# A change to a kernel

A Trainium2 kernel in raw Bass. Each change is traced through the code before it is run; then its result is given, and at the end why.

## The inputs

From the reference program:

~~~python
D_MODEL = 1024
BATCH = 1
SEQ = 256
DEPTH = 2
CHUNK = 64
Q_BLOCK = 128
EPS = 1e-6
NEG_INF = -1e30
GM_WIDTH = 512
GM_GROUPS = 4
GM_CH = GM_WIDTH // GM_GROUPS
GM_SPAN = 128
MLA_HEADS = 4
MLA_Q_RANK = 256
MLA_KV_RANK = 128
MLA_NOPE = 128
MLA_ROPE = 64
MLA_V = 128
ROPE_THETA = 10000.0
DIFF_HEADS = 4
DIFF_HEAD = 64
DIFF_V = 2 * DIFF_HEAD
REL_BUCKETS = 32
REL_MAX_DIST = 128
N_BRANCH = 3
BRANCH_WIDTH = 512
FFN_DENSE = 2816
N_EXPERTS = 8
TOP_K = 2
FFN_EXPERT = 3584
N_DENSE = (DEPTH + 1) // 2
N_MOE = DEPTH // 2
A_COLS = 2 * GM_WIDTH
C_Q_COLS = DIFF_HEADS * 2 * DIFF_HEAD
C_K_COLS = DIFF_HEADS * 2 * DIFF_HEAD
C_V_COLS = DIFF_HEADS * DIFF_V
IN_SIZES = (A_COLS, MLA_Q_RANK, MLA_KV_RANK, MLA_ROPE, C_Q_COLS, C_K_COLS, C_V_COLS)
IN_SPLITS = tuple(int(v) for v in np.cumsum(IN_SIZES)[:-1])
IN_WIDTH = int(sum(IN_SIZES))
kernel_name = 'hybrid_gmlp_mla_diffattn_moe_encoder'
~~~

The reference program's inputs, by name, type and shape:

~~~text
x: float32 [1, 256, 1024]
g_mix: float32 [2, 1024]
w_in: float32 [2, 1024, 3008]
gm_ln_g: float32 [2, 512]
gm_ln_b: float32 [2, 512]
gm_w_s: float32 [2, 4, 128, 128]
gm_b_s: float32 [2, 4, 128]
mla_g_cq: float32 [2, 256]
mla_g_ckv: float32 [2, 128]
mla_w_uq: float32 [2, 256, 768]
mla_w_ukv: float32 [2, 128, 1024]
diff_lq1: float32 [2, 64]
diff_lk1: float32 [2, 64]
diff_lq2: float32 [2, 64]
diff_lk2: float32 [2, 64]
diff_g_sub: float32 [2, 128]
rel_bias: float32 [32, 4]
w_gate: float32 [2, 3, 1024, 1024]
b_gate: float32 [2, 3, 1024]
w_branch: float32 [2, 3, 512, 1024]
w_o: float32 [2, 1024, 1024]
g_ffn: float32 [2, 1024]
ffn_w1: float32 [1, 1024, 2816]
ffn_w3: float32 [1, 1024, 2816]
ffn_w2: float32 [1, 2816, 1024]
moe_router: float32 [1, 1024, 8]
moe_w1: float32 [1, 8, 1024, 3584]
moe_w3: float32 [1, 8, 1024, 3584]
moe_w2: float32 [1, 8, 3584, 1024]
g_final: float32 [1024]
~~~

## The kernel

This version passes the check below. Parts that the changes do not touch are left out, as marked.

~~~python
import math
from contextlib import ExitStack
import concourse.bass as bass
from concourse import mybir
F32 = mybir.dt.float32
F32R = mybir.dt.float32r
I32 = mybir.dt.int32
ALU = mybir.AluOpType
ACT = mybir.ActivationFunctionType
AX = mybir.AxisListType
P = 128
TOKENS, D, DEPTH = 256, 1024, 2
NB = TOKENS // P
KD = D // P
# ... lines 15 to 17 left out
HEADS = 4
GM = 512
QR, KVR, NOPE, ROPE, VD = 256, 128, 128, 64, 128
HD = 64
QC = NOPE + ROPE
CW = QR + KVR + ROPE
FD, FE, NE = 2816, 3584, 8
# ... lines 25 to 28 left out
COLS = 32
TILES = P // COLS
SLOT = P
NM = NE + 1
EXTRA = 4
SLOTS = NE + EXTRA
PLAN = "LWLWLW"
LIGHT, CAP = PLAN.count("L"), 64
RANKED = NE - 1
# ... lines 38 to 43 left out
def wides_before(s):
    return PLAN[:s].count("W") if isinstance(s, int) else s - LIGHT
# ... lines 46 to 48 left out
PAIR = 1024
def pair_width(p):
    return min(PAIR, FE - PAIR * p)
def pair_units(p):
    return pair_width(p) // 256
ORDER = [(p, m, q) for p, m in ((0, 0), (0, 1), (1, 0), (1, 1), (0, 2), (2, 0), (2, 1), (1, 2), (3, 0), (3, 1), (2, 2), (3, 2))
# ... lines 55 to 60 stand in the diff
TAKEN = [14, 14, 23, 23, 35, 35, 40]
SPREAD = [31, 33]
SPREAD_ADDED = [33, 35]
# ... lines 64 to 68 left out
RING, EHI, EHI_WORK = 14, 4, 3
HI_OF = [n % 4 if n < 36 else (n - 36) % 3 for n in range(UNITS)]
# ... lines 71 to 78 left out
R_FFN = R_MIX + DEPTH * KD
# ... lines 80 to 83 left out
ROWS = R_BS + DEPTH * 4
G_ROUTE = R_FFN + KD
# ... lines 86 to 88 left out
T_LOW = T_IOTA + SLOT + 1
# ... lines 90 to 97 left out
MIX_UNITS = 34
G_DQ, G_DK, G_C, G_DV, G_V, G_U = range(6)
G_GATES = [6, 7, 8, 9, 10, 13]
G_BRS = [11, 12, 14, 15, 16, 17]
# ... lines 102 to 104 left out
RAW, HI = 4, 3
FSTEPS = -(-FD // 512)
FFN_UNITS = 6 * FSTEPS
LAYER0_UNITS = MIX_UNITS + FFN_UNITS
def group_units(g):
    if g >= G_O:
        return [MIX_UNITS - 4 + g - G_O, MIX_UNITS - 2 + g - G_O]
    first = sum(1 if i in G_BRS else 2 for i in range(g))
    return [first] if g in G_BRS else [first, first + 1]
def last_unit(g):
    return group_units(g)[-1]
# ... lines 116 to 125 left out
USES = (
# ... lines 127 to 129 left out
def nth_use(key):
    at = [k for k, _ in USES].index(key)
    bank = USES[at][1]
    return bank, sum(b == bank for _, b in USES[:at + 1])
def lambda_init(layer):
    return 0.8 - 0.6 * math.exp(-0.3 * layer)
def encoder(nc, ins, out):
    ctx = ExitStack()
    with ctx:
        arena_bytes = 211456
        base = -(-nc.sbuf_base // 512) * 512 + 1024
        ctx.enter_context(nc.sbuf_tensor("arena", [P, arena_bytes // 4], F32))
        def at(name, offset, shape, dtype=F32):
            size = 4
            for n in shape[1:]:
                size *= n
            assert offset + size <= arena_bytes, name
            return nc.alloc_sbuf_tensor_at(name, shape, dtype, offset=base + offset)
# ... lines 148 to 155 left out
        X = keep("X", [P, NB, D])
        over_xn = place[0]
        xn = keep("xn", [P, NB, D])
        over_h = place[0]
# ... lines 160 to 166 left out
        pcol = keep("pcol", [P, ROWS])
# ... lines 168 to 176 left out
        nrs = keep("nrs", [P, 5, NB])
# ... lines 178 to 183 left out
        def w(name, offset, shape, dtype=F32):
            return at(name, work + offset, shape, dtype)
# ... lines 186 to 244 left out
        fsil = w("fsil", o, [P, 4, TOKENS])
        fh = w("fh", o + 4096, [P, 4, TOKENS])
        fhi = [w(f"fhi{i}", o + 8192 + 8192 * i, [P, 4, TOKENS], F32R) for i in range(2)]
# ... lines 248 to 272 stand in the diff
        o += 12288
        yhi = at("yhi", over_h + 8192, [SLOT, D], F32R)
        ysb = at("ysb", over_h + 8192, [SLOT, 512])
        hid = at("hid", over_h + 12288, [SLOT, PAIR])
        eahi = at("eahi", over_mask, [P, 8, SLOT], F32R)
        ea32 = at("ea32", over_mask, [P, 8, CAP])
        Gm = at("Gm", over_mask + 4096, [P, NB, SLOT])
        Gg = at("Gg", over_mask + 5120, [P, NB, SLOT])
        GT = at("GT", over_mask + 6144, [SLOT, NB, P], F32R)
        GT32 = at("GT32", over_mask + 6144, [SLOT, NB, P])
        xs = xn[:, 0, :]
        place[0] = work + o
        lgT = at("lgT", over_h + 8192, [P, TOKENS])
        lg = keep("lg", [P, NB, NE])
        rank = keep("rank", [P, NB, NE])
        sel = keep("sel", [P, NB, NE])
        ex = keep("ex", [P, NB, NE])
        lmax = keep("lmax", [P, NB])
# ... lines 291 to 313 left out
        ones = keep("ones", [P, P])
# ... lines 315 to 317 left out
        he32 = keep("he32", [P, KD, CAP])
        big = [ctx.enter_context(nc.psum_tensor(f"big{i}", [P, 2, 512], F32)) for i in range(2)]
        small = ctx.enter_context(nc.psum_tensor("small", [P, 4, 512], F32))
        def sem(name):
            return ctx.enter_context(nc.semaphore(name))
# ... lines 323 to 335 left out
        raw_in = [sem(f"raw_in{i}") for i in range(RAW)]
# ... lines 337 to 340 left out
        unit_done = sem("unit_done")
        filled = [sem(f"filled{i}") for i in range(4)]
        freed = [sem(f"freed{i}") for i in range(4)]
# ... lines 344 to 385 left out
        br_read = [sem(f"br_read{i}") for i in range(2)]
        merged_ready = sem("merged_ready")
# ... lines 388 to 392 left out
        fhi_ready = sem("fhi_ready")
        flo_ready = sem("flo_ready")
        router_in = sem("router_in")
# ... lines 396 to 412 stand in the diff
        eunit_done = sem("eunit_done")
        picked_ready = sem("picked_ready")
        xn_ready = [sem(f"xn_ready{b}") for b in range(NB)]
# ... lines 416 to 419 left out
        xs_in = sem("xs_in")
        light_turned = sem("light_turned")
# ... lines 422 to 427 stand in the diff
        ahi_ready = sem("ahi_ready")
        alo_ready = sem("alo_ready")
# ... lines 430 to 447 left out
        skew = nc.dram_tensor("skew", [P, HEADS * (2 * TOKENS - 1)], F32, kind="Internal")
# ... lines 449 to 452 left out
        def mixer_unit(l, u):
            g = next(g for g in range(MIX_GROUPS) if u in group_units(g))
            j = group_units(g).index(u)
            if g < 6:
                c0 = (DQ0, DK0, C0, DV0, V0, U0)[g]
                cols = CW if g == G_C else 512
                src = w_in[l, 512 * j:512 * j + 512, c0:c0 + cols]
            elif g in G_GATES:
                n, half = divmod(G_GATES.index(g), 2)
                src = w_gate[l, n, 512 * j:512 * j + 512, 512 * half:512 * half + 512]
            elif g in G_BRS:
                n, half = divmod(G_BRS.index(g), 2)
                src = w_branch[l, n, :, 512 * half:512 * half + 512]
            else:
                half = g - G_O
                src = w_o[l, 512 * j:512 * j + 512, 512 * half:512 * half + 512]
# ... lines 469 to 471 left out
        def ffn_unit(f, m):
            wd = ffn_width(f)
            if m < 4:
                src = ins["ffn_w1" if m < 2 else "ffn_w3"]
                src = src[0, 512 * (m % 2):512 * (m % 2) + 512, 512 * f:512 * f + wd]
            else:
                src = ins["ffn_w2"][0, 512 * f:512 * f + wd, 512 * (m - 4):512 * (m - 4) + 512]
            return src.rearrange("(k p) n -> p k n", p=P)
# ... lines 480 to 483 left out
            if f:
                units += [(ffn_unit(f - 1, m), ffn_width(f - 1) // P, 512) for m in (4, 5)]
# ... lines 486 to 491 stand in the diff
        def hidden_tiles(p):
            if p == PAIRS - 1:
# ... lines 494 to 508 left out
        def group_end(l, g):
            return l * LAYER0_UNITS + last_unit(g) + 1
        def bc(ap, axis, shape):
            return ap.unsqueeze(axis).to_broadcast(shape)
        block = ctx.enter_context(nc.Block())
        @block.sync
        def _(sp):
            for b in range(NB):
                sp.dma_start(X[:, b, :], ins["x"][0, b * P:(b + 1) * P, :]).then_inc(x_in[b], 16)
            for u in range(NU):
                src, kt, cols = units[u]
                if u == 3:
                    sp.dma_start(tab[:, P:T_W], ins["table"][:, P:T_W]).then_inc(tab_in, 16)
                if u >= RAW:
                    sp.wait_ge(unit_done, u - RAW + 1)
                if u == 0:
                    sp.dma_start(raw[0][:, 0:2, :], src[:, 0:2, :]).then_inc(first_in, 16)
# ... lines 526 to 544 stand in the diff
                e = sp.value_load(metai[0:1, bass.ds(s, 1)], min_val=0, max_val=NE - 1)
                load_expert(s, e)
            sp.wait_ge(he_ready, 2 * last + 2)
            row = ins["g_final"].rearrange("(a d) -> a d", a=1).to_broadcast([P, D])
            sp.dma_start(gfin[:, :], row).then_inc(fin_in, 16)
            for b in range(NB):
                sp.wait_ge(x_ready, 12 + 2 * b + 2)
                sp.dma_start(out[0, b * P:(b + 1) * P, 512:1024], xn[:, b, 512:1024]).then_inc(out_done, 16)
            sp.wait_ge(out_done, 16 * 2 * NB)
        @block.gpsimd
        def _(pool):
            pool.dma_start(rb[:, :], ins["rel_bias"]).then_inc(rel_in, 16)
            pool.dma_start(onehot[:, :], ins["onehot"]).then_inc(rel_in, 16)
# ... lines 558 to 569 left out
            def middle_weights(l):
# ... lines 571 to 574 left out
                pool.dma_start(wuq[:, :, :], ins["mla_w_uq"][l].rearrange("(k p) n -> p k n", p=P)).then_inc(mix_in, 16)
                pool.dma_start(wukv[:, :], ins["mla_w_ukv"][l]).then_inc(mix_in, 16)
                pool.dma_start(wsT[0:CHUNK, :, :], ins["spatial"][l, 0:CHUNK]).then_inc(mix_in, 16)
                pool.dma_start(wsT[CHUNK:P, :, CHUNK:P], ins["spatial"][l, CHUNK:P, :, CHUNK:P]).then_inc(mix_in, 16)
            pool.wait_ge(raw_in[1], 16)
            for i, name in enumerate(("diff_lq1", "diff_lk1", "diff_lq2", "diff_lk2")):
                src = ins[name].rearrange("(a l) d -> a (l d)", a=1).to_broadcast([P, DEPTH * HD])
                pool.dma_start(lqk[:, i, :], src).then_inc(lqk_in, 16)
            pool.dma_start(rt[:, :, :], ins["router"].rearrange("(k p) e -> p k e", p=P)).then_inc(router_in, 16)
# ... lines 584 to 591 left out
            for b, (c, keys) in enumerate(((0, P), (P, TOKENS))):
                src = bass.AP(skew, TOKENS - 1 - b * P, [[skew_row - 1, P], [width, HEADS], [1, keys]])
                pool.dma_start(bmask[:, :, c:c + keys], src).then_inc(bias_in, 16)
# ... lines 595 to 633 left out
        def _(act):
# ... lines 635 to 696 left out
            def mixer(l):
# ... lines 698 to 773 left out
                for j in range(2):
                    bank, n = nth_use((l, f"AV{j}"))
                    act.wait_ge(freed[bank], n)
# ... lines 777 to 799 left out
            def dense():
                norm(1, R_FFN, MIX_UNITS)
                for f in range(FSTEPS):
# ... lines 803 to 809 left out
                    act.activation(fhi[f % 2][:, 0:nt, :], fh[:, 0:nt, :], ACT.Copy).then_inc(fhi_ready, 1)
                split_to(LAYER0_UNITS)
            act.dma_start(tab[:, T_ID:T_ID + P], ins["table"][:, T_ID:T_ID + P]).then_inc(ident_in, 16)
            act.dma_start(pcol[:, :], ins["columns"]).then_inc(cols_in, 16)
            act.wait_ge(eps_ready, 1)
            mixer(0)
# ... lines 816 to 824 stand in the diff
                    act.wait_ge(eunit_done, UNITS * (s - 1) + before)
                if n == 0:
                    act.activation(ehi[0][:, 0:1024], eraw[0][:, 0:1024], ACT.Copy).then_inc(ehi_begun, 1)
                    act.activation(ehi[0][:, 1024:2048], eraw[0][:, 1024:2048], ACT.Copy).then_inc(ehi_ready, 1)
                    return
                act.activation(ehi[HI_OF[n]][:, :], eraw[n % RING][:, :], ACT.Copy).then_inc(ehi_ready, 1)
            def gathered(s, i):
                act.wait_ge(gather_done, 2 * s + i + 1)
                for k in range(4):
                    c = G_ROUTE + 4 * i + k
                    a = act.activation(hehi[:, 4 * i + k, :], gather_place(i, k), ACT.Copy, scale=pcol[:, c:c + 1])
                a.then_inc(hehi_ready, 1)
            def outputs(s):
                act.wait_ge(gcol_ready, s + 1)
                act.wait_ge(eunit_done, UNITS * s + UNITS)
                if not (isinstance(s, int) and s == 0):
                    act.wait_ge(gather_done, 2 * s + 4)
                if is_light(s):
                    act.activation(yhi[:, 0:512], small[:, 0, :], ACT.Copy, scale=gcol[:, 0:1]).then_inc(yhi_ready, 1)
                else:
                    act.activation(yhi[:, :], flat2(small[:, 0:2, :]), ACT.Copy, scale=gcol[:, 0:1]).then_inc(yhi_ready, 1)
# ... lines 846 to 851 left out
            def turned(s, t):
                act.wait_ge(hid_turned, HE * wides_before(s) + t + 1)
                hi, _ = turn_tiles(t)
                act.activation(hi.rearrange("p a n -> p (a n)"), small[:, turn_bank(t), :], ACT.Copy).then_inc(ahi_ready, 1)
            def slot(s):
                for n in range(UNITS):
# ... lines 858 to 860 left out
                    for p in range(PAIRS):
                        if n == unit_end(p, 0) + 4:
                            act.wait_ge(eunit_done, UNITS * s + unit_end(p, 0) + 1)
# ... lines 864 to 870 left out
                    if n in HE_TAKEN and not is_light(s + 1):
                        act.wait_ge(eunit_done, UNITS * s + unit_end(PAIRS - 1, 1) + 1)
# ... lines 873 to 875 left out
            def light_slot(s, i, final=False):
                for n in range(UNITS):
                    if n == 3 and i:
                        outputs(s - 1)
                    for p in range(PAIRS):
                        if n == unit_end(p, 0):
                            act.wait_ge(eunit_done, UNITS * s + n + 1)
# ... lines 883 to 886 left out
                        if n == TURNS[2 * p]:
                            act.wait_ge(light_turned, PAIRS * i + p + 1)
                            tiles = light_width(p) // P
                            src = small[:, turn_bank(2 * p), 0:2 * tiles * CAP].rearrange("p (j h t) -> p j h t", j=tiles, h=2)
                            dst = light_tiles(p)[:, 0:2 * tiles, :].rearrange("p (h j) t -> p j h t", h=2)
                            act.activation(dst, src, ACT.Copy).then_inc(light_taken, 1)
                    if n in HE_TAKEN and not final:
                        act.wait_ge(eunit_done, UNITS * s + unit_end(PAIRS - 1, 1) + 1)
# ... lines 895 to 897 left out
                    elif n == GATES_TAKEN:
                        act.wait_ge(gt_done, s + 1)
                        act.wait_ge(final_spread, 2)
                        act.activation(flat2(GT32[:, :, :]), small[:, 2, 0:NB * P], ACT.Copy).then_inc(gt_ready, 1)
# ... lines 902 to 906 left out
            def tokens_taken(b, ks, turned):
                act.wait_ge(norm_turned, 12 + turned)
                for k in ks:
                    act.activation(hT[:, k, P * b:P * b + P], turned_place(b, k), ACT.Copy,
                                   scale=pcol[:, G_ROUTE + k:G_ROUTE + k + 1]).then_inc(xt_act, 1)
# ... lines 912 to 914 left out
            tokens_taken(1, range(4), 3)
            squares(1, 0)
            tokens_taken(1, (5, 7), 4)
# ... lines 918 to 927 stand in the diff
            for s in range(LOOP):
                if is_light(s):
                    light_slot(s, lights_before(s))
# ... lines 931 to 937 left out
            act.wait_ge(eunit_done, UNITS * last + UNITS)
            act.activation(ysb[:, :], small[:, 0, :], ACT.Copy).then_inc(y_half, 1)
# ... lines 940 to 958 left out
        def _(dve):
            steps = [0]
            def own(ins):
                steps[0] += 1
                ins.then_inc(dve_step, 1)
# ... lines 964 to 973 left out
            def turned_lo(n, gain, half):
                for k in range(4 * half, 4 * half + 4):
                    if k % 2 == 0:
                        dve.wait_ge(norm_hi, KD * n + k + 2)
# ... lines 978 to 1280 left out
            def dense():
                norm(1, R_FFN, MIX_UNITS)
                scale_taken(1)
                for f in range(FSTEPS):
# ... lines 1285 to 1288 left out
                    dve.wait_ge(unit_done, b + 2)
                    dve.tensor_tensor(fsil[:, 0:nt, :], flat2(big[0][:, :, :])[:, 0:n].rearrange("p (t n) -> p t n", t=nt),
                                      bc(rsb, 1, [P, nt, TOKENS]), ALU.mult).then_inc(fz_ready, 1)
                    split_to(b + 5)
                    dve.wait_ge(unit_done, b + 4)
# ... lines 1294 to 1301 left out
                for half in range(2):
                    for b in range(NB):
                        if b == 0:
                            dve.wait_ge(first_block, 2 + half + 1)
                        else:
                            dve.wait_ge(unit_done, LAYER0_UNITS - 1 + half)
# ... lines 1308 to 1310 left out
                        part = X[:, b, 512 * half:512 * half + 512]
                        dve.scalar_tensor_tensor(part, small[:, 2 * b + half, :], nrs[:, 1, b:b + 1], part,
# ... lines 1313 to 1317 left out
            dve.memset(mmask[0:CHUNK, CHUNK:P], MASKED)
            own(dve.memset(mmask[0:CHUNK, SCORE - CHUNK:SCORE], MASKED))
            mixer(0)
# ... lines 1321 to 1329 stand in the diff
            other = bc(lg[:, :, :], 2, [P, NB, NE, NE])
            p1, p2 = (t[:, :, :].rearrange("p b (e f) -> p b e f", e=NE) for t in (pair, pair2))
            dve.tensor_tensor(p1, other, mine, ALU.is_gt)
            own(dve.tensor_tensor(p2, other, mine, ALU.is_equal))
# ... lines 1334 to 1344 stand in the diff
            def first_picked():
                for b in range(NB):
                    i = dve.tensor_scalar(Gm[:, b, 0:CAP], tab[:, T_IOTA + 1:T_IOTA + CAP + 1], pos[:, b, 0:1], nrs[:, 3, b:b + 1],
                                          ALU.is_equal, ALU.mult)
                i.then_inc(picked_ready, 1)
            def picked(s):
                if isinstance(s, int):
                    own(dve.tensor_copy(cq[:, :, :], qP[:, :, :, s]))
                else:
# ... lines 1354 to 1361 left out
                    dve.tensor_reduce(cq[:, :, :], there[:, :, :, :], AX.X, ALU.add).then_inc(cq_made, 1)
# ... lines 1363 to 1395 left out
            def own_work(s, n, light, final=False):
# ... lines 1397 to 1404 left out
                if n in SPREAD_ADDED and not (isinstance(s, int) and s == 0):
# ... lines 1406 to 1408 left out
            def gathered(s, i):
                dve.wait_ge(hehi_ready, 2 * wides_before(s) + i + 1)
                for k in range(4):
                    c = G_ROUTE + 4 * i + k
                    d = dve.scalar_tensor_tensor(helo[:, 4 * i + k, :], gather_place(i, k), pcol[:, c:c + 1],
                                                 hehi[:, 4 * i + k, :].bitcast(F32), ALU.mult, ALU.subtract)
# ... lines 1415 to 1421 stand in the diff
                for b in range(NB):
                    dve.tensor_scalar(qS[:, 1, b, 0:NE], ex[:, b, :], lrec[:, b:b + 1], None, ALU.mult)
                own(dve.tensor_scalar(qS[:, 0, :, 0:NE], pos[:, :, :], -1.0, None, ALU.add))
                dve.tensor_copy(qS[:, :, :, NE:NM], qS[:, :, :, 0:1])
                own(dve.tensor_copy(cq[:, :, :], qS[:, :, :, 0]))
            def ranked():
                others = counts[:, 1:NE]
                shape = [P, RANKED, RANKED]
                less, even = (t[:, 0, 0:RANKED * RANKED].rearrange("p (e f) -> p e f", e=RANKED) for t in (pair, pair2))
                before = tab[:, T_LOW:T_LOW + NE * NE].rearrange("p (e f) -> p e f", e=NE)[:, 1:NE, 1:NE]
# ... lines 1432 to 1488 left out
            def light_gathered(s, i, width=CAP):
                if width == CAP:
                    dve.wait_ge(gather_done, 2 * s + i + 1)
                else:
                    dve.wait_ge(hehi_ready, 2 * wides_before(s) + i + 1)
                src = big[i][:, 1, 0:4 * width].rearrange("p (k t) -> p k t", k=4)[:, :, 0:CAP]
                gain = pcol[:, G_ROUTE + 4 * i:G_ROUTE + 4 * i + 4]
                d = dve.tensor_tensor(he32[:, 4 * i:4 * i + 4, :], src, bc(gain, 2, [P, 4, CAP]), ALU.mult)
# ... lines 1497 to 1507 stand in the diff
            gate_values()
            slot_places()
# ... lines 1510 to 1514 left out
            def slot(s):
                for n in range(UNITS):
                    unit_lo(s, n)
                    own_work(s, n, False)
                    for p in range(PAIRS):
                        if n == unit_end(p, 1) + 3:
                            dve.wait_ge(eunit_done, UNITS * s + unit_end(p, 1) + 1)
# ... lines 1522 to 1536 left out
            def light_slot(s, final=False):
                for n in range(UNITS):
                    own_work(s, n, True, final)
                    for p in range(PAIRS):
                        if n == unit_end(p, 1):
                            dve.wait_ge(eunit_done, UNITS * s + n + 1)
                            dve.wait_ge(sil_done, PAIRS * s + p + 1)
                            cols = slice(0, light_width(p))
                            dve.tensor_tensor(hid[:, cols], hid[:, cols], big[1][:, 0, cols], ALU.mult).then_inc(act_done, 1)
# ... lines 1546 to 1558 left out
            for i in range(4):
# ... lines 1560 to 1562 left out
                dve.tensor_tensor(part, part, big[half][:, b, :], ALU.add).then_inc(end_added, 1)
# ... lines 1564 to 1575 left out
        def _(pe):
# ... lines 1577 to 1609 left out
            def token_pair(us, outs, ahi, alo, k0, between, late):
                for b in range(NB):
                    for half, u in enumerate(us):
# ... lines 1613 to 1615 left out
                        rows = slice(b * P, b * P + P)
# ... lines 1617 to 1664 left out
            def turn(o, src, n=P):
                return pe.transpose(o, src, ident[0:n, 0:n])
# ... lines 1667 to 1736 left out
            def logits(b, ks):
                for k in ks:
                    if k < 4 or not b:
                        pe.wait_ge((xt_act, xt_dve)[k // 4], 4 * b + k % 4 + 1)
                    else:
                        pe.wait_ge((xt_dve, xt_act)[k % 2], (4, 8)[k % 2] + k // 2 - 1)
                    rows = slice(COLS * (k % TILES), COLS * (k % TILES) + COLS)
                    i = pe.matmul(big[0][rows, 0, P * b:P * b + P], rt[:, k, :], hT[:, k, P * b:P * b + P], start=k < TILES,
                                  stop=k >= KD - TILES)
                return i
            def mixer(l):
# ... lines 1748 to 1866 left out
                pe.wait_ge(br_read[0], 3 * l + 1)
# ... lines 1868 to 1871 left out
                pe.wait_ge(br_read[0], 3 * l + 2)
                branch(l, 4)
                pe.wait_ge(br_read[1], 3 * l + 2)
                def merged_turned(half):
                    pe.wait_ge(merged_ready, 4 * l + 3 + half)
# ... lines 1877 to 1879 left out
                for j in range(2):
                    if j and l:
                        wait_out(l, "MT2", "MT3")
# ... lines 1883 to 1886 left out
                    for g in (G_O, G_O + 1):
                        if not j:
                            pe.wait_ge(br_read[g % 2], 3 * l + 3)
# ... lines 1890 to 1895 left out
            def dense():
                for f in range(FSTEPS + 1):
                    if f < FSTEPS:
                        b = ffn_base(f)
                        for m in range(2):
                            if f:
                                pe.wait_ge((fz_ready, fh_ready)[m], f)
                            first = f == 0 and m == 0
# ... lines 1904 to 1920 left out
            dense()
            mixer(1)
            pe.wait_ge(router_in, 16)
# ... lines 1924 to 1943 stand in the diff
                    pe.wait_ge(gt_ready, s + 1)
                    pe.wait_ge(y_ready, s + 1)
                    pe.wait_ge(act_done, PAIRS * (s + 1) + PAIRS - 1)
                elif final:
# ... lines 1948 to 1950 left out
                for half in range(2):
                    rows, cols = slice(0, SLOT), slice(512 * half, 512 * half + 512)
                    if is_light(s):
                        rows, cols = slice(CAP * half, CAP * half + CAP), slice(0, 512)
                    pe.matmul(big[half][:, 1, :], GT[rows, b, :], yhi[rows, cols], start=True, stop=False)
                    i = pe.matmul(big[half][:, 1, :], GT[rows, b, :], ylo[rows, cols], start=False, stop=True)
                i.then_inc(final_spread if final else spread_done, 1)
            def gates_turned(s):
                pe.wait_ge(gg_ready, s + 1)
                for b in range(NB):
                    i = turn(small[:, 2, b * P:b * P + P], Gg[:, b, :])
# ... lines 1962 to 1973 stand in the diff
                for b in range(NB):
                    i = pe.matmul(small[:, 2, 0:1], Gm[:, b, :], tab[:, T_TOK + b:T_TOK + b + 1], start=b == 0, stop=b == NB - 1)
                i.then_inc(numbered, 1)
            def gather(s, rows):
                pe.wait_ge(xs_in, 16 * s)
                if not (isinstance(s, int) and s < 2):
                    pe.wait_ge(spread_added, 2 * s - 2)
                for j in range(2):
# ... lines 1982 to 1984 left out
                    i.then_inc(gather_done, 1)
# ... lines 1986 to 1990 left out
            def slot(s):
                for n in range(UNITS):
                    p, m, q = ORDER[n]
                    tiles = unit_view(ehi[HI_OF[n]], n).shape[1]
                    if n in (0, 2):
                        pe.wait_ge(he_ready, 2 * s + 1 + n // 2)
# ... lines 1997 to 2004 left out
                    else:
                        pe.wait_ge(ehi_ready, UNITS * wides_before(s) + n + 1)
# ... lines 2007 to 2019 left out
                    for k in range(tiles):
                        if n == 0 and k == 1:
                            pe.wait_ge(ehi_ready, UNITS * wides_before(s) + 1)
                        for half in halves:
                            high(half, k)
                    pe.wait_ge(elo_ready, UNITS * wides_before(s) + n + 1)
# ... lines 2026 to 2028 left out
                    i.then_inc(eunit_done, 1)
# ... lines 2030 to 2035 left out
                    for t in range(HE):
# ... lines 2037 to 2041 left out
                        elif t == 4:
# ... lines 2043 to 2045 left out
                        for k in range(4):
                            c = 512 * (t % 2) + k * P
                            i = turn(small[:, turn_bank(t), SLOT * k:SLOT * k + SLOT], hid[:, c:c + P], SLOT)
                        i.then_inc(hid_turned, 1)
                    between(s, n)
# ... lines 2051 to 2057 stand in the diff
                    if m == 2:
                        pe.wait_ge(light_taken, PAIRS * i + p + 1)
                        if p == 0 and q == 0:
                            if i:
# ... lines 2062 to 2069 stand in the diff
                    def products(k, stop):
                        t = tiles * q + k
                        start = t == 0 and (m < 2 or p == 0)
                        for side in range(2):
                            d = pe.matmul(out[CAP * side:CAP * side + CAP, 0:cols], x32[:, t, :],
                                          raw32[:, k, cols * side:cols * side + cols], start=start, stop=stop)
                        return d
                    for k in range(tiles):
                        d = products(k, k == tiles - 1 and (n == UNITS - 1 or (m < 2 and tiles * q + k == KD - 1)))
                    d.then_inc(eunit_done, 1)
# ... lines 2080 to 2109 left out
            for b in range(NB):
                pe.wait_ge(y_half, 1)
                for half in range(2):
                    rows = slice(CAP * half, CAP * half + CAP)
# ... lines 2114 to 2146 left out
COLUMNS = ("g_mix", "g_ffn", "mla_g_cq", "mla_g_ckv", "diff_g_sub", "gm_b_s")
# ... lines 2148 to 2151 left out
def expert_units(w1, w3, w2):
    import numpy as np
    out = np.empty((NE, UNITS, P, 2048), np.float32)
    for n, (p, m, q) in enumerate(ORDER):
        if m < 2:
            rows = D // pair_units(p)
# ... lines 2158 to 2164 left out
def kernel(**inputs):
# ... lines 2166 to 2170 left out
    rows = np.concatenate([np.reshape(inputs[name], (-1, P)) for name in COLUMNS])
# ... lines 2172 to 2183 left out
~~~

## The check

Each version is built for the chip and then run in the instruction-level simulator with its race detector on. The run must end, and the outputs must be finite and agree with the reference within bounds. A version can fail by a data race, a semaphore race, a deadlock, NaN or inf, wrong values, a read of memory that it has not written, or a refusal by the build. The simulator fills memory that was never written with NaN and refuses most reads of bytes that still belong to an earlier tile.

## Change 1, to the kernel above

~~~diff
--- before.py
+++ after.py
@@ -55,6 +55,22 @@
          for q in range(pair_units(p))]
 UNITS = len(ORDER)
 assert UNITS == 42 and pair_width(PAIRS - 1) == 512
+FIRST = [4, 5, 6, 7, "H", 8, 9, 10, 11, 12, 13, "E0", "E1", 0, 1, 2, 3, "E2", "E3",
+         4, 5, 6, 7, 8, 9, 10, 11, 12] + list(range(14))
+assert len(FIRST) == UNITS
+FIRST_EARLY, EXTRAS = 7, [n for n, k in enumerate(FIRST) if isinstance(k, str)]
+def first_before(n):
+    users = [m for m in range(n) if FIRST[m] == FIRST[n]]
+    return users[-1] + 1 if users else 0
+def early_after(n):
+    ends = [last_unit(G_BRS[1]), group_units(G_GATES[5])[0], last_unit(G_GATES[5]), last_unit(G_GATES[5]),
+            last_unit(G_BRS[2]), last_unit(G_BRS[3]), last_unit(G_BRS[4])]
+    return (DEPTH - 1) * LAYER0_UNITS + ends[n] + RAW
+def loads_before(s, n):
+    k = n % RING
+    if isinstance(s, int) and s == 0:
+        return FIRST[:n].count(FIRST[n])
+    return FIRST.count(k) + UNITS // RING * (s - 1) + n // RING
 def unit_end(p, m):
     return max(n for n, (p2, m2, _) in enumerate(ORDER) if (p2, m2) == (p, m))
 TURNS = [10, 10, 19, 19, 31, 31, 37]
@@ -248,25 +264,27 @@
         flo = [w(f"flo{i}", o + 12288 + 8192 * i, [P, 4, TOKENS], F32R) for i in range(2)]
         ehi = [w(f"ehi{i}", 8192 * i, [P, 2048], F32R) for i in range(EHI_WORK)]
         ehi.append(at("ehi3", over_h, [P, 2048], F32R))
-        E_GATES, E_MERGED = 7, 3
         o = 8192 * (RAW + HI)
-        at_unit = [o + 8192 * i for i in range(E_GATES + E_MERGED)]
-        at_unit += [8192 * (EHI_WORK + i) for i in range(RING - E_GATES - E_MERGED)]
-        assert at_unit[-1] + 8192 <= o
+        at_unit = [8192 * (EHI_WORK + i) for i in range(4)]
+        at_unit += [o + 8192 * i for i in (3, 6, 0, 7, 4, 1, 5, 2, 8, 9)]
+        assert len(at_unit) == RING and at_unit[3] + 8192 == o
         eraw = [w(f"eraw{i}", a, [P, 2048]) for i, a in enumerate(at_unit)]
         elo = [w(f"elo{i}", a, [P, 2048], F32R) for i, a in enumerate(at_unit)]
-        o += 8192 * (E_GATES + E_MERGED)
+        o += 8192 * (RING - 4)
+        extra = {f"E{i}": w(f"extra{i}", 8192 * i, [P, 2048]) for i in range(EHI_WORK)}
+        extra["E3"] = at("extra3", over_h, [P, 2048])
+        extra["H"] = w("extra4", o, [P, 2048])
         hehi = w("hehi", o, [P, KD, SLOT], F32R)
         helo = w("helo", o + 4096, [P, KD, SLOT], F32R)
         gfin = w("gfin", o, [P, D])
-        pair = w("pair", o, [P, NB, NE * NE])
-        pair2 = w("pair2", o + 512, [P, NB, NE * NE])
-        prod = w("prod", o + 1024, [P, 2, NB, RANKED * RANKED])
-        mm = w("mm", o + 2048, [P, NM, NM])
-        tmp = w("tmp", o + 2560, [P, EXTRA, NM])
-        tmp2 = w("tmp2", o + 3072, [P, 2, NB, EXTRA * NM])
-        pick = w("pick", o + 4096, [P, EXTRA, NM])
-        ranks = w("ranks", o + 4608, [P, RANKED, RANKED])
+        pair = w("pair", o + 8192, [P, NB, NE * NE])
+        pair2 = w("pair2", o + 8704, [P, NB, NE * NE])
+        prod = w("prod", o + 9216, [P, 2, NB, RANKED * RANKED])
+        mm = w("mm", o + 10240, [P, NM, NM])
+        tmp = w("tmp", o + 10752, [P, EXTRA, NM])
+        tmp2 = w("tmp2", o + 11008, [P, 2, NB, EXTRA * NM])
+        pick = w("pick", o + 11776, [P, EXTRA, NM])
+        ranks = w("ranks", o + 12032, [P, RANKED, RANKED])
         last_hi = w("last_hi", o + 8192, [P, 4, SLOT], F32R)
         last_lo = w("last_lo", o + 10240, [P, 4, SLOT], F32R)
         last32 = w("last32", o + 8192, [P, 4, CAP])
@@ -396,17 +414,13 @@
         fin_in = sem("fin_in")
         xt_act = sem("xt_act")
         xt_dve = sem("xt_dve")
-        lgt_ready = sem("lgt_ready")
-        logits_turned = sem("logits_turned")
-        logits_done = sem("logits_done")
+        route_dve = sem("route_dve")
+        route_pe = sem("route_pe")
         counts_read = sem("counts_read")
-        lmax_ready = sem("lmax_ready")
         lexp_ready = sem("lexp_ready")
-        sel_ready = sem("sel_ready")
-        pos_done = sem("pos_done")
-        counted = sem("counted")
         routed = sem("routed")
         eraw_in = [sem(f"eraw_in{i}") for i in range(RING)]
+        extra_in = {n: sem(f"extra_in{n}") for n in EXTRAS if FIRST[n] in ("H", "E3")}
         ehi_ready = sem("ehi_ready")
         ehi_begun = sem("ehi_begun")
         elo_ready = sem("elo_ready")
@@ -422,6 +436,8 @@
         light_taken = sem("light_taken")
         gg_ready = sem("gg_ready")
         gather_done = sem("gather_done")
+        first_rows = sem("first_rows")
+        first_taken = [sem(f"first_taken{j}") for j in range(2)]
         he_ready = sem("he_ready")
         sil_done = sem("sil_done")
         act_done = sem("act_done")
@@ -486,6 +502,26 @@
         assert len(units) == LAYER0_UNITS
         units += [(mixer_unit(1, u), 4, CW if u in (4, 5) else 512) for u in range(MIX_UNITS)]
         NU = len(units)
+        def unit_in(engine, s, n):
+            if isinstance(s, int) and s == 0 and n in extra_in:
+                engine.wait_ge(extra_in[n], 16)
+            elif isinstance(s, int) and s == 0 and n in EXTRAS:
+                i = int(FIRST[n][1])
+                engine.wait_ge(raw_in[i], 16 * (len(range(i, NU, RAW)) + 1))
+            else:
+                k = FIRST[n] if isinstance(s, int) and s == 0 else n % RING
+                engine.wait_ge(eraw_in[k], 16 * (loads_before(s, n) + 1))
+        def raw_unit(s, n):
+            if isinstance(s, int) and s == 0:
+                return extra[FIRST[n]] if n in EXTRAS else eraw[FIRST[n]]
+            return eraw[n % RING]
+        def load_first(engine, n):
+            src = ins["experts"][0, n, :, :]
+            if n in EXTRAS:
+                done = extra_in[n] if n in extra_in else raw_in[int(FIRST[n][1])]
+            else:
+                done = eraw_in[FIRST[n]]
+            engine.dma_start(raw_unit(0, n)[:, :], src).then_inc(done, 16)
         def unit_view(t, n):
             p, m, _ = ORDER[n]
             return t[:, :].rearrange("p (k n) -> p k n", n=pair_width(p) if m < 2 else D)
@@ -526,19 +562,36 @@
                     sp.dma_start(raw[0][:, 2:4, :], src[:, 2:4, :]).then_inc(raw_in[0], 16)
                     continue
                 sp.dma_start(raw[u % RAW][:, 0:kt, 0:cols], src).then_inc(raw_in[u % RAW], 16)
-            def load_expert(s, e, first=False):
+                for n in range(FIRST_EARLY):
+                    if early_after(n) != u:
+                        continue
+                    if n == 2:
+                        sp.wait_ge(br_read[0], 3 * (DEPTH - 1) + 1)
+                    elif n == 6:
+                        sp.wait_ge(br_read[1], 3 * (DEPTH - 1) + 2)
+                    load_first(sp, n)
+            for n in range(FIRST_EARLY, UNITS):
+                if n == 7:
+                    sp.wait_ge(unit_done, group_end(DEPTH - 1, G_BRS[5]))
+                elif n == 8:
+                    sp.wait_ge(br_read[1], 3 * DEPTH)
+                elif n == 9:
+                    sp.wait_ge(merged_ready, 4 * DEPTH)
+                    sp.wait_ge(freed[3], nth_use((DEPTH - 1, "MT3"))[1])
+                elif n == 11:
+                    sp.wait_ge(unit_done, NU - 2)
+                elif n == 13:
+                    sp.wait_ge(unit_done, NU)
+                elif n == 18:
+                    sp.wait_ge(route_pe, 1)
+                elif n > 18:
+                    sp.wait_ge(eunit_done, first_before(n))
+                load_first(sp, n)
+            def load_expert(s, e):
                 for n in range(UNITS):
-                    if not first or n >= RING:
-                        sp.wait_ge(eunit_done, UNITS * s + (n - RING + 1))
-                    elif n == 0:
-                        sp.wait_ge(merged_ready, 4 * DEPTH)
-                    elif n == E_GATES:
-                        sp.wait_ge(freed[3], nth_use((DEPTH - 1, "MT3"))[1])
-                    elif n == E_GATES + E_MERGED:
-                        sp.wait_ge(unit_done, NU)
+                    sp.wait_ge(eunit_done, UNITS * s + (n - RING + 1))
                     src = ins["experts"][bass.ds(e, 1), n, :, :].rearrange("e p n -> p (e n)")
                     sp.dma_start(eraw[n % RING][:, :], src).then_inc(eraw_in[n % RING], 16)
-            load_expert(0, 0, first=True)
             sp.wait_ge(routed, 1)
             last = sp.value_load(metai[0:1, SLOTS:SLOTS + 1], min_val=NE - 1, max_val=SLOTS - 1)
             with sp.Fori(1, last + 1) as s:
@@ -816,9 +869,11 @@
             dense()
             mixer(1)
             def unit_hi(s, n):
-                act.wait_ge(eraw_in[n % RING], 16 * (UNITS // RING * s + n // RING + 1))
+                unit_in(act, s, n)
                 before = hi_before(n)
-                if before > 0 or not isinstance(s, int):
+                if isinstance(s, int) and s == 1 and before <= 0:
+                    act.wait_ge(eunit_done, EXTRAS[-1] + 1)
+                elif before > 0 or not isinstance(s, int):
                     act.wait_ge(eunit_done, UNITS * s + before)
                 elif s > 1:
                     assert is_light(s - 1)
@@ -918,10 +973,12 @@
             squares(1, 1).then_inc(ss_ready, 1)
             act.wait_ge(var_ready, 4)
             act.activation(nsd[:, 3, :], nvar[:, 3, :], ACT.Sqrt, scale=1.0 / D, bias=eps[:, :]).then_inc(sd_ready, 1)
+            act.wait_ge(first_rows, 1)
+            act.activation(hid[:, 0:256], big[0][:, 1, 0:256], ACT.Copy).then_inc(first_taken[0], 1)
             act.wait_ge(rs_ready, 4)
             for b in range(NB):
                 act.activation(xn[:, b, :], X[:, b, :], ACT.Copy, scale=nrs[:, 3, b:b + 1]).then_inc(xn_ready[b], 1)
-            act.wait_ge(lmax_ready, 1)
+            act.wait_ge(route_dve, 3)
             for b in range(NB):
                 i = act.activation(ex[:, b, :], lg[:, b, :], ACT.Exp, bias=lmax[:, b:b + 1], scale=nrs[:, 3, b:b + 1])
             i.then_inc(lexp_ready, 1)
@@ -1321,9 +1378,9 @@
             dense()
             mixer(1)
             variance(3)
-            dve.wait_ge(logits_done, 1)
-            dve.tensor_copy(lgT[:, :], big[0][:, 0, 0:TOKENS]).then_inc(lgt_ready, 1)
-            dve.wait_ge(logits_turned, 1)
+            dve.wait_ge(route_pe, 1)
+            dve.tensor_copy(lgT[:, :], big[0][:, 0, 0:TOKENS]).then_inc(route_dve, 1)
+            dve.wait_ge(route_pe, 2)
             own(dve.tensor_copy(lg[:, :, :], small[:, 1, 0:NB * NE].rearrange("p (b e) -> p b e", b=NB)))
             low = bc(tab[:, T_LOW:T_LOW + NE * NE].rearrange("p (e f) -> p e f", e=NE), 1, [P, NB, NE, NE])
             mine = bc(lg[:, :, :], 3, [P, NB, NE, NE])
@@ -1334,11 +1391,11 @@
             own(dve.tensor_tensor(p2, p2, low, ALU.mult))
             own(dve.tensor_tensor(p1, p1, p2, ALU.add))
             own(dve.tensor_reduce(rank[:, :, :], p1, AX.X, ALU.add))
-            dve.tensor_scalar(sel[:, :, :], rank[:, :, :], 2.0, None, ALU.is_lt).then_inc(sel_ready, 1)
+            dve.tensor_scalar(sel[:, :, :], rank[:, :, :], 2.0, None, ALU.is_lt).then_inc(route_dve, 1)
             own(dve.tensor_reduce(lmax[:, :], lg[:, :, :], AX.X, ALU.max, negate=True))
             norm_scale(3)
-            dve.tensor_tensor(lmax[:, :], lmax[:, :], nrs[:, 3, :], ALU.mult).then_inc(lmax_ready, 1)
-            dve.wait_ge(pos_done, 1)
+            dve.tensor_tensor(lmax[:, :], lmax[:, :], nrs[:, 3, :], ALU.mult).then_inc(route_dve, 1)
+            dve.wait_ge(route_pe, 3)
             places = small[:, 1, 0:NB * NE].rearrange("p (b e) -> p b e", b=NB)
             own(dve.scalar_tensor_tensor(pos[:, :, :], places, 1.0, sel[:, :, :], ALU.add, ALU.mult))
             iota = tab[:, T_IOTA:T_IOTA + SLOT]
@@ -1415,7 +1472,7 @@
                 d.then_inc(he_ready, 1)
             def gate_values():
                 dve.wait_ge(lexp_ready, 1)
-                dve.wait_ge(sel_ready, 1)
+                dve.wait_ge(route_dve, 2)
                 own(dve.tensor_tensor(ex[:, :, :], ex[:, :, :], sel[:, :, :], ALU.mult))
                 own(dve.tensor_reduce(lsum[:, :], ex[:, :, :], AX.X, ALU.add))
                 own(dve.reciprocal(lrec[:, :], lsum[:, :]))
@@ -1497,11 +1554,16 @@
                 if width == CAP:
                     d.then_inc(he_ready, 1)
             first_picked()
-            dve.wait_ge(counted, 1)
+            dve.wait_ge(route_pe, 4)
             dve.tensor_copy(counts[:, NE:NM], small[:, 0, 0:1])
             dve.tensor_copy(counts[:, 0:NE], small[:, 0, 0:NE]).then_inc(counts_read, 1)
-            for j in range(2):
-                light_gathered(0, j)
+            dve.wait_ge(first_rows, 1)
+            dve.tensor_copy(hid[:, 256:512], big[0][:, 1, 256:512]).then_inc(first_taken[1], 1)
+            dve.wait_ge(gather_done, 2)
+            for side in range(2):
+                rows = big[1][:, 1, :].rearrange("p (k h t) -> p h k t", k=4, h=2)[:, side]
+                gain = pcol[:, G_ROUTE + 4 * side:G_ROUTE + 4 * side + 4]
+                dve.tensor_tensor(he32[:, 4 * side:4 * side + 4, :], rows, bc(gain, 2, [P, 4, CAP]), ALU.mult).then_inc(he_ready, 1)
             dve.wait_ge(counts_read, 1)
             ranked()
             extra_slots()
@@ -1924,20 +1986,20 @@
             logits(0, range(KD))
             logits(1, range(4))
             tokens_turned(1, (range(4, KD),))
-            logits(1, range(4, KD)).then_inc(logits_done, 1)
+            logits(1, range(4, KD)).then_inc(route_pe, 1)
             brief()
-            pe.wait_ge(lgt_ready, 1)
+            pe.wait_ge(route_dve, 1)
             for b in range(NB):
                 i = pe.matmul(small[:, 1, NE * b:NE * b + NE], lgT[:, b * P:b * P + P], tab[:, T_SUM:T_SUM + NE], start=True, stop=True)
-            i.then_inc(logits_turned, 1)
+            i.then_inc(route_pe, 1)
             busy(2)
-            pe.wait_ge(sel_ready, 1)
+            pe.wait_ge(route_dve, 2)
             tri = tab[:, T_TRI:T_TRI + P]
             pe.matmul(small[:, 1, 0:NE], tri, sel[:, 0, :], start=True, stop=True)
             pe.matmul(small[:, 1, NE:2 * NE], ones[:, :], sel[:, 0, :], start=True, stop=False)
-            pe.matmul(small[:, 1, NE:2 * NE], tri, sel[:, 1, :], start=False, stop=True).then_inc(pos_done, 1)
+            pe.matmul(small[:, 1, NE:2 * NE], tri, sel[:, 1, :], start=False, stop=True).then_inc(route_pe, 1)
             pe.matmul(small[:, 0, 0:NE], ones[:, :], sel[:, 0, :], start=True, stop=False)
-            pe.matmul(small[:, 0, 0:NE], ones[:, :], sel[:, 1, :], start=False, stop=True).then_inc(counted, 1)
+            pe.matmul(small[:, 0, 0:NE], ones[:, :], sel[:, 1, :], start=False, stop=True).then_inc(route_pe, 1)
             brief()
             def spread(s, b, final):
                 if b == 0:
@@ -1962,12 +2024,15 @@
                 i.then_inc(gt_done, 1)
             def first_gather():
                 pe.wait_ge(picked_ready, 1)
+                for b in range(NB):
+                    for side in range(2):
+                        i = pe.matmul(big[0][CAP * side:CAP * side + CAP, 1, :], Gm[:, b, 0:CAP],
+                                      X[:, b, 512 * side:512 * side + 512], start=b == 0, stop=b == NB - 1)
+                i.then_inc(first_rows, 1)
                 for j in range(2):
-                    for k in range(4):
-                        for b in range(NB):
-                            f = (4 * j + k) * P
-                            i = pe.matmul(big[j][:, 1, CAP * k:CAP * k + CAP], X[:, b, f:f + P], Gm[:, b, 0:CAP], start=b == 0,
-                                          stop=b == NB - 1)
+                    pe.wait_ge(first_taken[j], 1)
+                    for k in (2 * j, 2 * j + 1):
+                        i = turn(big[1][:, 1, k * P:k * P + P], hid[:, k * P:k * P + P])
                     i.then_inc(gather_done, 1)
             def rows_numbered(s):
                 pe.wait_ge(picked_ready, s + 1)
@@ -2051,7 +2116,9 @@
             def light_slot(s, i, final=False):
                 for n in range(UNITS):
                     p, m, q = ORDER[n]
-                    if n == 0:
+                    if isinstance(s, int) and s == 0 and n in (0, 2):
+                        pe.wait_ge(he_ready, n // 2 + 1)
+                    elif n == 0:
                         pe.wait_ge(he_ready, 2 * s + 2)
                     if m < 2 and q == 0 and p:
                         pe.wait_ge((sil_done, act_done)[m], PAIRS * s + p)
@@ -2062,8 +2129,8 @@
                                 pe.wait_ge(y_ready, s)
                             else:
                                 pe.wait_ge(counts_read, 1)
-                    pe.wait_ge(eraw_in[n % RING], 16 * (UNITS // RING * s + n // RING + 1))
-                    raw32 = unit_view(eraw[n % RING], n)
+                    unit_in(pe, s, n)
+                    raw32 = unit_view(raw_unit(s, n), n)
                     tiles = raw32.shape[1]
                     cols = light_width(p) if m < 2 else 512
                     out, x32 = (big[m][:, 0, :], he32) if m < 2 else (small[:, 0, :], light_tiles(p))
~~~

### Trace

1. Hunks in order.
   - FIRST, `first_before`, `early_after` and `loads_before` describe a new load order for slot 0.
   - `at_unit` is permuted. E0 to E3 and H are added, and `pair` to `ranks` move to o+8192 and up.
   - `route_dve` and `route_pe` replace six semaphores. `extra_in`, `first_rows` and `first_taken` are new.
   - `unit_in`, `raw_unit` and `load_first` are new, and SP issues slot 0 partly inside the unit loop.
   - ACT's `unit_hi` waits change. ACT and DVE each copy half of `big[0][:, 1, :]` to `hid`.
   - DVE forms `he32` from `big[1]`.
   - PE's first gather becomes row products plus four transposes. Its light slot uses the new waits and views.

2. Load counts. FIRST has 19 + 9 + 14 = 42 entries. Buffers 0 to 3 occur twice, 4 to 12 three times, and 13 twice (n = 10, 41). For slot 1, n = 0, `loads_before` gives 2 + 0 + 0, so the wait is 48, the third load of `eraw[0]`. Slot 1's n = 13 waits for the third load of buffer 13. The SP guard for slot 1, n = 0 is 42 - 14 + 1 = 29, which is unit 28, the last user of buffer 0. For s = 2 the formula adds 3. The counts agree.

3. Borrowed semaphores. NU = 70 + 34 = 104. `raw_in[0]` has 26 loads, and u = 0 gives it one increment beside `first_in`. E0 therefore waits for 16 * 27. E0 and E1 load after `unit_done` 102, which covers units 100 and 101. E2 loads after 104 (set at n = 13), and unit 102 used `raw[2]`. Buffers 0 to 3 lie at 8192 * (3..6), over `raw[3]` and the hi buffers, and also follow 104. This closes.

4. Early loads. `early_after` gives within layer 1: 23+4, 24+4, 25+4, 25+4, 26+4, 27+4, 28+4, the last being u = 102 < 104. At each such u the SP has already waited `unit_done` u-3, so the named unit is finished. n = 2 also waits `br_read[0]` 4 and n = 6 `br_read[1]` 5, and those depend on units already issued. Which mixer tiles lie under each buffer is in left-out lines, so no fault can be read there.

5. Extras against later writers. E0 to E2 share bytes with `ehi[0..2]` and E3 with `ehi3`. Slot 1's first conversions wait `eunit_done` EXTRAS[-1]+1 = 19, so units 11, 12, 17 and 18 are done. E3 covers 8192 bytes at over_h. Its load waits `route_pe` 1, after the last logits matmul. H lies under `hehi`, which is first written after unit_end(3, 1), long after unit 4. Every repeat load waits `first_before`: n = 19 waits 1, n = 28 waits 14, and n = 41 waits 11. No cycle appears.

6. Moved scratch: 8192+512, 8704+512, 9216+784 = 10000, 10240+324, 10752+144, 11008+576 = 11584, 11776+144, 12032+196 = 12228. The limit is 12288 and each piece ends before the next. It overlaps `last32`, which ACT writes only after PE's turn of pair 3. That turn needs DVE's `act_done`, issued after the routing work. It closes.

7. Merged semaphores. `route_pe` rises only on PE: logits 1, turned 2, places 3, counts 4. `route_dve` rises only on DVE: lgT 1, sel 2, lmax 3. Each wait names the old event, and one ordered engine makes each value unambiguous.

8. Does ACT's early wait on `first_rows` make a cycle? `first_rows` needs `picked_ready`, which needs `pos` and `nrs[:, 3]`. The latter needs `sd_ready`, which ACT signals just before waiting. `lexp_ready` is needed only by `gate_values()`, called after `first_picked()`. No cycle is found.

9. Values. Side h puts features 512h..512h+511 on partitions 64h..64h+63, in different quadrants, so the two `start` flags do not clear each other. Transpose k puts feature 512h + 128k + f at column 128k + 64h + t. The "p (k h t) -> p h k t" view with `side` and gain 4*side + k matches `he32`. PE waits `he_ready` 1 for tiles 0 to 3 (n = 0, 1) and 2 at n = 2 for tiles 4 to 7. Values are right when the reads are clean.

10. `hid` lifetime. The transposes read it before any eunit. ACT's first slot 0 write follows `eunit_done` of unit_end(0, 0), later on PE, which completes in order. This closes.

11. What orders the two readers of `big[0][:, 1, :]`? ACT: `act.wait_ge(first_rows, 1)`, then `act.activation(hid[:, 0:256], big[0][:, 1, 0:256], ACT.Copy)`. DVE: `dve.wait_ge(first_rows, 1)`, then `dve.tensor_copy(hid[:, 256:512], big[0][:, 1, 256:512])`. Columns 0:256 and 256:512 of 512 fp32 are one 2 KiB bank, and both cover all four quadrants. The Trainium skill's PSUM page says two engines on one bank and quadrant at the same time collide, reads against reads and disjoint columns included, and that colliding reads return wrong data.

12. Is another edge between them printed? `first_taken[0]` and `first_taken[1]` are waited on only by PE. ACT waits on nothing from DVE after `first_rows`. DVE's previous waits include `route_pe` 4 and, earlier, `sd_ready`, which precedes ACT's copy. DVE has only first_picked and two small `counts` copies before its wait, while PE still streams four 512-column fp32 products. Both engines are thus normally parked on the same increment and start together.

13. How do older lines share a bank? `light_gathered` with the wide width waits `hehi_ready`, although `he32` uses nothing from `hehi`; that holds DVE off the bank until ACT has read it. `turned_lo` waits `norm_hi` for k + 2 before handling k. The removed first gather had DVE alone reading both banks. Where `turned_place` puts tiles is left out, so it does not show whether an unordered ACT and DVE read is tolerated elsewhere.

14. Weighing. Load counts, aliases, routing waits and the transposed layout all close as far as the printed lines show. One place stays open: the unordered ACT and DVE reads of `big[0]` bank 1, released by the same increment. It should be met at the first gather, before slot 0. The remaining doubt is whether the check treats a pair of reads as a bank conflict. The forecast is a PSUM bank conflict, reported as a data race.

Verdict before the run: it fails with a data race (chance of passing: 40 in 100).

### Result

The version failed with a data race.

~~~text
PsumBankConflict: PSUM bank conflict (core 0): Activation READ(big0) and the earlier DVE READ(big0) both use PSUM bank 1, partitions 0-31, and nothing orders them: the earlier instruction is DVE instruction #469 and engine Activation is only synchronized with DVE instructions through #466.
Prior Instruction I-3558 : DVE TensorCopy wait:S[first_rows]>=1 out=[dt.float32@hid_189_set+256:[[1024, 128], [1, 256]]] in=[dt.float32@big0_set+768:[[1024, 128], [1, 256]]]  update:S[first_taken1]++1
Current Instruction I-1687 : ACT Activation wait:S[first_rows]>=1 out=[dt.float32@hid_189_set:[[1024, 128], [1, 256]]] in=[dt.float32@big0_set+512:[[1024, 128], [1, 256]], 0, 1, 0] func=ActivationFunctionType.Copy  update:S[first_taken0]++1
~~~

## Trying a fix

Steps 11 and 12 found it: Activation I-1687 and DVE I-3558 (#469) both read big0 bank 1, released by the same first_rows increment. DVE must also wait for first_taken[0], which ACT's copy raises and PE takes first anyway.

~~~diff
--- before.py
+++ after.py
@@ -1559,4 +1559,5 @@
             dve.tensor_copy(counts[:, 0:NE], small[:, 0, 0:NE]).then_inc(counts_read, 1)
             dve.wait_ge(first_rows, 1)
+            dve.wait_ge(first_taken[0], 1)
             dve.tensor_copy(hid[:, 256:512], big[0][:, 1, 256:512]).then_inc(first_taken[1], 1)
             dve.wait_ge(gather_done, 2)
~~~

ACT's completed read now precedes the DVE read of the bank. ACT reaches its copy without anything that DVE issues after its own wait, so no cycle arises, and first_taken[0] has a single increment that two engines may wait for. PE's transposes write big[1], a different bank. The main risk is a second fault hidden by the first, in the new load order or in left-out mixer tiles under the early buffers; the printed counts and aliases close, so a pass is likely. Chance of passing: 86 in 100.

The patched version passed the check.

The run confirms the patched version in the check; it was not run on a chip. The patch cures the fault and gives up only the overlap of the two copies; the split over ACT and DVE stays. "DVE must also wait" is too strong, since an order with ACT second would serve as well. The order behind `first_taken[0]` makes the kept `first_rows` wait redundant. No printed line shows another place to mend.

## Why change 1 failed

The rule, from the Trainium skill's PSUM page, is that two engines must not access one bank and quadrant at once, reads against reads included; the message reports the two reads because nothing orders them. Before the change DVE alone read the gather's banks, in its own order. A chip would be harmed if the reads overlap: the page measured ScalarE read with VectorE read as error 1004 with wrong data. This kernel on a chip: not run.

The trace in hindsight. The forecast was right. Step 11 decided it, and step 12 rightly found no edge between the copies. Three details are false.
- Step 1, "replace six semaphores": seven are removed (`lgt_ready`, `logits_turned`, `logits_done`, `lmax_ready`, `sel_ready`, `pos_done`, `counted`).
- Step 12, "ACT waits on nothing from DVE after `first_rows`": `act.wait_ge(route_dve, 3)` follows, though after the copy.
- Step 12 sets `first_picked` beside "while PE still streams", but PE's products wait `picked_ready`, which `first_picked` raises; only the `counts` copies can overlap them.

Steps 3 to 6, 8, 12 and 13 touch left-out lines (the places of `raw` and the hi buffers, mixer tiles, `HE_TAKEN`, `light_tiles`, `norm_scale`, `turned_place`). The failing run settles step 14's doubt: the check counts two reads as a conflict. The patched version's pass bears out that the missing edge was the fault.

To carry over. When a change lets two of TensorE, ScalarE and VectorE use one PSUM tile, two readers included, check that their parts lie in different banks or quadrants, or that a semaphore orders the two accesses. Disjoint columns and a shared producer wait are not enough.
